# A change to a kernel

A Trainium2 kernel in Tile. Each change is traced through the code before it is run; then its result is given, and at the end why.

## The inputs

From the reference program:

~~~python
D_MODEL = 1024
BATCH = 1
SEQ = 512
DEPTH = 2
HEAD_DIM = 64
ROPE_THETA = 500000.0
ROT_DIMS = HEAD_DIM // 4
NORM_EPS = 1e-6
D_FF = 2816
Q_BLOCK = 128
MASK_BIG = 1e30
NSA_HEADS = 8
NSA_KV_GROUPS = 2
NSA_HPG = NSA_HEADS // NSA_KV_GROUPS
CMP_LEN = 32
CMP_STRIDE = 16
CMP_HIDDEN = 2 * HEAD_DIM
SEL_LEN = 64
SEL_TOPN = 16
SEL_LOCAL = 2
WIN_LEN = 512
DIL_HEADS = 8
DIL_PAIRS = ((128, 1), (512, 4), (2048, 16))
MLA_HEADS = 16
MLA_Q_RANK = 256
MLA_KV_RANK = 128
MLA_NOPE = 64
MLA_ROPE = 32
MLA_V = 64
NSA_Q_W = NSA_HEADS * HEAD_DIM
NSA_KV_W = NSA_KV_GROUPS * HEAD_DIM
NSA_GATE_W = 3 * NSA_HEADS
DIL_W = DIL_HEADS * HEAD_DIM
EVEN_IN_SPLITS = (NSA_Q_W,) + (NSA_KV_W,) * 6 + (NSA_GATE_W,) + (DIL_W,) * 3
EVEN_IN_W = sum(EVEN_IN_SPLITS)
EVEN_OUT_W = NSA_Q_W + DIL_W
MLA_IN_W = MLA_Q_RANK + MLA_KV_RANK + MLA_ROPE
N_EVEN = (DEPTH + 1) // 2
N_ODD = DEPTH // 2
CTX_LEN = 256
GRID_W = 64
N_MIXERS = 3
MIXER_POOL = 0
MIXER_ATTN = 1
MIXER_RET = 2
ATTN_HEADS = 8
def setup_inputs(seed=0):
    out = dict(first_inputs(seed))
    for name, value in second_inputs(seed + 1).items():
        if name != "x":
            out[name + "_2"] = value
    return out
def setup_inputs(seed=0):
    import zlib
    import numpy as np
    out = dict(_drawn_inputs(seed))
    spreads = {}
    factors = {'ffn1_norm': 4.299,
     'ffn2_norm': 4.75,
     'mix_norm': 6.912,
     'nsa_cmp_pos_k': 8.0,
     'nsa_cmp_pos_v': 2.686,
     'mla_q_norm': 8.0,
     'mla_kv_norm': 8.0,
     'final_norm': 2.759,
     'ctx_2': 5.181,
     'ada_b_2': 3.743,
     'pool_b_2': 8.0,
     'pool_scale_2': 3.966,
     'attn_q_gain_2': 8.0,
     'attn_k_gain_2': 8.0,
     'ffn_conv_b_2': 32.722}
    for name, (base, spread) in spreads.items():
        noise = np.random.default_rng([zlib.crc32(name.encode()), seed]).standard_normal(out[name].shape)
        drawn = base * np.exp(spread * noise) if base else spread * noise
        out[name] = jnp.asarray(drawn.astype(out[name].dtype))
    for name, factor in factors.items():
        out[name] = (out[name] * factor).astype(out[name].dtype)
    return out
~~~

## The kernel

This version passes the check below. Parts that the changes do not touch are left out, as marked.

~~~python
import math
from contextlib import ExitStack, contextmanager
import numpy as np
import concourse.bacc as bacc
import concourse.bass as bass
import concourse.tile as tile
from concourse import mybir
from concourse.bass_utils import run_bass_kernel_spmd
F32 = mybir.dt.float32
F32R = mybir.dt.float32r
BF = mybir.dt.bfloat16
I32 = mybir.dt.int32
AF = mybir.ActivationFunctionType
OP = mybir.AluOpType
AX = mybir.AxisListType
PSUM = bass.MemoryType.PSUM
D, S, C, FF = 1024, 512, 256, 2816
KD = D // 128
KF = FF // 128
NB = S // 128
EPS = 1e-6
# ... lines 22 to 31 left out
EV_W = tuple(sum(n for _, n in g) for g in EV_GROUPS)
def _rope_np(theta, pos, dims):
    inv = (np.float32(theta) ** (-np.arange(0, dims, 2, dtype=np.float32) / np.float32(dims))).astype(np.float32)
    ang = pos.astype(np.float32)[:, None] * inv[None, :]
    return np.cos(ang).astype(np.float32), np.sin(ang).astype(np.float32)
def _by_block(t):
    return np.ascontiguousarray(t.reshape(NB, 128, -1).transpose(1, 0, 2))
def constants():
# ... lines 40 to 42 left out
    c["ident"] = np.eye(128, dtype=f)
    c["causal"] = np.where(p[None, :] <= p[:, None], 0.0, NEG).astype(f)
    d = p[:, None] + 384 - np.arange(512)[None, :]
    cnt = ((d >= 0) & (d <= 128)).astype(int) + ((d >= 0) & (d % 4 == 0)) + ((d >= 0) & (d % 16 == 0))
    c["dil"] = np.where(cnt > 0, np.log(np.maximum(cnt, 1)) * 8.0, NEG).astype(f)
    t = np.arange(S)
    n = np.arange(32)
    ok = (16 * n[None, :] + 31 <= t[:, None]) & (n[None, :] < 31)
    c["cmpneg"] = _by_block(np.where(ok, 0.0, NEG).astype(f))
    c["cmpone"] = _by_block(ok.astype(f))
    co, si = _rope_np(500000.0, t, 16)
    c["ropep"] = _by_block(np.concatenate([co, co, -si, si], 1))
    co, si = _rope_np(500000.0, t, 32)
    c["ropem"] = _by_block(np.concatenate([co, co, -si, si], 1))
# ... lines 57 to 62 stand in the diff
            if e < w // 2:
                edge[g, 0, e] = w / (e + w // 2)
            u = 8 - e
            if u < w // 2:
                edge[g, 1, e] = w / (u + w // 2)
    c["edge"] = np.ascontiguousarray(np.broadcast_to(edge.reshape(1, 64), (128, 64)))
    return c
def _cols(v):
    return np.asarray(v).reshape(-1, 128).T
COLS = {}
def _pack_cols(a):
    parts, at = [], 0
    for name, v in a:
# ... lines 76 to 78 left out
        parts.append(m)
    return np.ascontiguousarray(np.concatenate(parts, 1))
def _ktiles(w):
    return w.reshape(w.shape[0] // 128, 128, w.shape[1])
def _up(wa, wb):
    k, n = wa.shape
    a = wa.reshape(KD, 128, n // 128, 128).transpose(2, 1, 0, 3)
    b = wb.reshape(KD, 128, n // 128, 128).transpose(2, 1, 0, 3)
    return np.ascontiguousarray(np.stack([a, b], 2)).reshape(n // 128, 128, 2048)
def _pairs(w, k0, k1):
    n = w.shape[1]
    t = w[k0 * 128:k1 * 128].reshape(k1 - k0, 128, n // 256, 2, 128).transpose(2, 1, 3, 0, 4)
    return np.ascontiguousarray(t).reshape(n // 256, 128, 2 * (k1 - k0) * 128)
def _down(w):
    out = np.zeros((12, 128, 2048), w.dtype)
    for i, (k0, k1) in enumerate(PARTS):
        out[4 * i:4 * i + 4, :, :2 * (k1 - k0) * 128] = _pairs(w, k0, k1)
    return out
def _rows(w, cuts):
    out = []
    for at, n in cuts:
        t = _ktiles(w)[:, :, at:at + n]
        out.append(t)
    t = np.concatenate(out, 2)
    k, _, n = t.shape
    h = k // 2
    return np.ascontiguousarray(t.reshape(2, h, 128, n).transpose(0, 2, 1, 3)).reshape(2, 128, h * n)
def pack(i):
# ... lines 107 to 109 left out
    o["xT"] = np.ascontiguousarray(i["x"][0].T.reshape(KD, 128, S).transpose(1, 0, 2))
    o["ctxT"] = np.ascontiguousarray(i["ctx_2"][0].T.reshape(KD, 128, C).transpose(1, 0, 2))
    up, dn = [], []
    for l in range(2):
        for b in (1, 2):
            up.append(_up(i[f"ffn{b}_w_gate"][l], i[f"ffn{b}_w_up"][l]))
            dn.append(_down(i[f"ffn{b}_w_down"][l]))
    for l in range(2):
        w = i["ffn_w_up_2"][l]
        up.append(_up(w[:, :FF], w[:, FF:]))
        dn.append(_down(i["ffn_w_down_2"][l]))
    o["up"] = np.stack(up)
    o["down"] = np.stack(dn)
    ev = np.zeros((12, 128, 2048), f)
    for g, cuts in enumerate(EV_GROUPS):
# ... lines 125 to 128 left out
    for n in "kv":
        o["cw1" + n] = np.ascontiguousarray(
            i[f"nsa_cmp_{n}_w1"][0].reshape(16, 128, 128).transpose(1, 0, 2)).reshape(128, 2048)
    w2k = i["nsa_cmp_k_w2"][0]
    o["cw2"] = np.ascontiguousarray(np.concatenate([w2k, w2k, i["nsa_cmp_v_w2"][0]], 1))
    o["mlain"] = _rows(i["mla_w_in"][0], ((0, 416),))
    wq = i["mla_w_uq"][0].reshape(2, 128, 4, 4, 96)
    wq = np.concatenate([wq[..., :64].reshape(2, 128, 4, 256), wq[..., 64:].reshape(2, 128, 4, 128)], 3)
    o["wuq"] = np.ascontiguousarray(wq.transpose(2, 1, 0, 3)).reshape(4, 128, 768)
    wk = i["mla_w_ukv"][0].reshape(128, 4, 4, 128)
    wk = np.concatenate([wk[..., :64].reshape(128, 4, 256), wk[..., 64:].reshape(128, 4, 256)], 2)
    o["wukv"] = np.ascontiguousarray(wk).reshape(128, 2048)
    o["mlaout"] = _pairs(i["mla_w_out"][0], 0, 8)
    wqkv = i["attn_w_qkv_2"][0]
# ... lines 143 to 149 stand in the diff
    cols = [("f1", i["ffn1_norm"]), ("f2", i["ffn2_norm"]), ("mix", i["mix_norm"]), ("fin", i["final_norm"]),
            ("nw", i["norm_w_2"]), ("pb", i["pool_b_2"]), ("psc", i["pool_scale_2"]), ("ab", i["ada_b_2"]),
            ("mq", i["mla_q_norm"]), ("mkv", i["mla_kv_norm"]),
            ("cw", i["ffn_conv_w_2"]), ("cb", i["ffn_conv_b_2"]), ("c", i["c_2"]), ("cc", i["c_ctx_2"]),
            ("posk", pk.T), ("posv", pv.T)]
    o["cols"] = _pack_cols(cols)
    o["gains"] = np.ascontiguousarray(np.concatenate([i["attn_q_gain_2"], i["attn_k_gain_2"]], 0).reshape(1, 256))
    return o
class Net:
    def __init__(self, tc, aps, ctx):
        self.tc, self.nc, self.a, self.ctx = tc, tc.nc, aps, ctx
        nc = self.nc
# ... lines 162 to 168 stand in the diff
            nc.sync.dma_start(t, aps["xT"][:, k])
            self.x.append(t)
        self.cols = self.cst.tile([128, aps["cols"].shape[1]], F32, name="cols")
        nc.scalar.dma_start(self.cols, aps["cols"])
        self.ident = self.cst.tile([128, 128], F32, name="ident")
        nc.scalar.dma_start(self.ident, aps["ident"])
        self.identr = self.cst.tile([128, 128], F32R, name="identr")
        nc.vector.tensor_copy(self.identr, self.ident)
        self.identb = self.cst.tile([128, 128], BF, name="identb")
        nc.vector.tensor_copy(self.identb, self.ident)
        causal = self.act.tile([128, 128], F32, name="causal", tag="dg", bufs=2)
# ... lines 180 to 182 left out
        self.ones = self.cst.tile([128, 128], F32, name="ones")
        nc.vector.memset(self.ones, 1.0)
        self.mean = self.cst.tile([128, 1], F32, name="mean")
        nc.vector.memset(self.mean, 1.0 / D)
    def col(self, name, i, n=1):
        at, w = COLS[name]
        assert i + n <= w
        return self.cols[:, at + i:at + i + n]
    @contextmanager
    def phase(self, name, **banks):
        with self.psum(name, **banks):
            with self.sbuf(name) as tp:
                yield tp
    @contextmanager
    def psum(self, name, **banks):
        with self.tc.tile_pool(name=name + "_ps", bufs=1, space=PSUM, reuse_waits="tile") as ps:
            self.ps, self.banks = ps, banks
            yield ps
    @contextmanager
    def sbuf(self, name):
        with self.tc.tile_pool(name=name + "_sb", bufs=1, reuse_waits="tile") as tp:
            self.tp = tp
            yield tp
    def bank(self, tag, name=None, dt=F32, n=512):
        return self.ps.tile([128, n], dt, name=name or tag, tag=tag, bufs=self.banks[tag])
    def tmp(self, tag, bufs, n=512, dt=F32, shape=None, name=None):
        return self.tp.tile(shape or [128, n], dt, name=name or tag, tag=tag, bufs=bufs)
    def raw(self, src, n=2048):
        t = self.wp.tile([128, 2048], F32, name="raw", tag="raw", bufs=2)
        self.nc.sync.dma_start(t[:, :n], src)
        return t
    def unit(self, src, n=2048, chunk=1024):
        nc = self.nc
        raw = self.raw(src, n)
        out = []
        for at in range(0, n, chunk):
            m = min(chunk, n - at)
            h = self.wp.tile([128, 1024], F32R, name="whi", tag="whi", bufs=3)
            l = self.wp.tile([128, 1024], F32R, name="wlo", tag="wlo", bufs=3)
            nc.scalar.copy(h[:, :m], raw[:, at:at + m])
            nc.vector.tensor_tensor(l[:, :m], raw[:, at:at + m], h[:, :m], op=OP.subtract)
            out.append((h, l))
        return out, chunk
    @staticmethod
    def blk(u, at, n=128):
        u, chunk = u
        h, l = u[at // chunk]
        at %= chunk
        assert at + n <= chunk
        return h[:, at:at + n], l[:, at:at + n]
    def mm3(self, ps, w, x, start, stop):
        mm = self.nc.tensor.matmul
        mm(ps, w[0], x[0], start=start, stop=False)
        mm(ps, w[0], x[1], start=False, stop=False)
        mm(ps, w[1], x[0], start=False, stop=stop)
    def split(self, h, l, src, scale=None):
# ... lines 239 to 245 left out
    def rsqrt(self, y, v, tmp):
        nc = self.nc
        nc.vector.tensor_scalar(tmp.bitcast(I32), v.bitcast(I32), 1, None, op0=OP.logical_shift_right)
        nc.vector.tensor_scalar(y.bitcast(I32), tmp.bitcast(I32), -1.0, float(0x5F3759DF), op0=OP.mult, op1=OP.add)
        for _ in range(3):
            nc.vector.tensor_tensor(tmp, y, y, op=OP.mult)
            nc.vector.scalar_tensor_tensor(tmp, tmp, -0.5, v, op0=OP.mult, op1=OP.mult)
            nc.vector.scalar_tensor_tensor(y, tmp, 1.5, y, op0=OP.add, op1=OP.mult)
    def pair(self, k):
        h = self.act.tile([128, S], F32R, name="xh", tag=f"xh{k}")
        l = self.act.tile([128, S], F32R, name="xl", tag=f"xl{k}")
        return h, l
    def squares(self, ss, k, src, scale=1.0):
        nc = self.nc
        if k == 0:
            nc.scalar.activation(ss, src, AF.Square, scale=scale)
        else:
            q = self.act.tile([128, S], F32, name="sq", tag="sq", bufs=2)
            n = src.shape[1]
            nc.scalar.activation(q[:, :n], src, AF.Square, scale=scale)
            nc.vector.tensor_tensor(ss, ss, q[:, :n], op=OP.add)
    def newss(self, n=S):
        t = self.act.tile([128, S], F32, name="ss", tag="ss", bufs=2)
        return t[:, :n]
    def scaled(self, g):
        xs, ss = [None] * KD, []
        def split(k):
            xs[k] = self.pair(k)
            self.split(*xs[k], self.x[k], g(k))
        def sq(k):
            if not ss:
                ss.append(self.newss())
            self.squares(ss[0], k, self.x[k])
        return (xs, ss), split, sq
    def meansq(self, ss, tag="ps", rows=D):
        nc = self.nc
        n = ss.shape[1] // 128
        ps = self.bank(tag, "pr")
        for b in range(n):
            nc.tensor.matmul(ps[:, b:b + 1], ss[:, b * 128:b * 128 + 128], self.mean, start=True, stop=True)
        v = self.act.tile([128, 16], F32, name="rv", tag="rv", bufs=4)
        return ps[:, 0:n], v, n
    def rnorm(self, ss, tag="ps"):
        nc = self.nc
        ps, v, n = self.meansq(ss, tag)
# ... lines 291 to 296 stand in the diff
        ps = self.bank(tag, "pR")
        for b in range(n):
            dg = self.act.tile([128, 128], F32, name="dg", tag="dg", bufs=2)
            nc.vector.tensor_scalar(dg, self.ident, r[:, b:b + 1], None, op0=OP.mult)
            nc.tensor.matmul(ps[:, b * 128:b * 128 + 128], self.ones, dg, start=True, stop=True)
        R = self.tmp(name, 1)
        nc.scalar.copy(R[:, :n * 128], ps[:, :n * 128])
        return R[:, :n * 128]
    def swiglu(self, f, op, after):
        nc = self.nc
        xs, ss = op
        with self.phase(f"ffn{f}", ps=8):
            R = None
            wait = []
            def evac(j, pg, pu):
                gt = self.tmp("gt", 3)
                nc.vector.tensor_tensor(gt, pg, R, op=OP.mult)
                nc.scalar.activation(gt, gt, AF.Silu)
                ut = self.tmp("ut", 3)
                nc.vector.tensor_tensor(ut, pu, R, op=OP.mult)
# ... lines 317 to 320 left out
                al.append((h, l))
            for i, (k0, k1) in enumerate(PARTS):
                al = []
                for j in range(k0, k1):
                    u = self.unit(self.a["up"][f, j])
                    pg, pu = self.bank("ps", "pg"), self.bank("ps", "pu")
                    for k in range(KD):
                        self.mm3(pg, self.blk(u, k * 128), xs[k], k == 0, k == KD - 1)
                    for k in range(KD):
                        self.mm3(pu, self.blk(u, 1024 + k * 128), xs[k], k == 0, k == KD - 1)
                    if j == 0:
                        r = self.rnorm(ss[0])
                        wait = [(j, pg, pu)]
                        continue
                    if j == 1:
                        R = self.spread(r)
# ... lines 337 to 340 left out
                for m2 in range(4):
                    u = self.unit(self.a["down"][f, 4 * i + m2, :, :2 * n * 128], 2 * n * 128)
                    for mm in range(2):
                        m = 2 * m2 + mm
                        ps = self.bank("ps", "pd")
                        for k in range(n):
                            self.mm3(ps, self.blk(u, (mm * n + k) * 128), al[k], k == 0, k == n - 1)
                        nc.vector.scalar_tensor_tensor(self.x[m], ps, 0.5, self.x[m], op0=OP.mult, op1=OP.add)
                        if i == 2:
# ... lines 350 to 358 stand in the diff
            u = self.unit(src[m2])
            for mm in range(2):
                m = 2 * m2 + mm
                ps = self.bank("s", "pd")
                for k in range(KD):
                    self.mm3(ps, self.blk(u, (mm * KD + k) * 128), moving[k], k == 0, k == KD - 1)
                g = 1.0 if gate is None else gate(m)
                nc.vector.scalar_tensor_tensor(self.x[m], ps, g, self.x[m], op0=OP.mult, op1=OP.add)
                for fn in after:
                    fn(m)
        for fn in late:
            for m in range(KD):
                fn(m)
    def rope(self, view, half, tab):
        nc = self.nc
        h = view.shape[1]
        w = 2 * half
# ... lines 376 to 380 left out
        nc.vector.tensor_tensor(u[:, :, 0:half], view[:, :, half:w], tb(w, w + half), op=OP.mult)
        nc.vector.tensor_tensor(u[:, :, half:w], view[:, :, 0:half], tb(w + half, 2 * w), op=OP.mult)
        nc.vector.tensor_tensor(view, t, u, op=OP.add)
    def project(self, units, n, xs, evac, nb=NB, tag="s"):
        ps = {}
        for half in range(2):
            u = self.unit(units[half], 4 * n, 2 * n)
            for b in range(nb):
                if half == 0:
                    ps[b] = self.bank(tag, "pj")
                for kk in range(4):
                    k = 4 * half + kk
                    x = xs[k]
                    xb = (x[0][:, b * 128:b * 128 + 128], x[1][:, b * 128:b * 128 + 128])
                    w = self.blk(u, kk * n, n)
                    self.mm3(ps[b][:, :n], xb, w, k == 0, k == KD - 1)
                if half == 1:
                    evac(b, ps[b])
    def units_attention(self, units, scale, skew=3):
# ... lines 400 to 461 left out
    def even(self, op, after, late):
        nc = self.nc
        a = self.a
        xs, ss = op
        SC = 0.125
        self.o = [None] * KD
        with self.phase("ev", s=4, t=2, o=2) as keep:
# ... lines 469 to 482 left out
            with self.sbuf("ev_a") as tp:
                r = None
                g0, g1 = {}, {}
# ... lines 486 to 698 left out
    def mla(self, op, after, late):
        nc = self.nc
        a = self.a
        xs, ss = op
        self.o = [None] * KD
        scale = 96.0 ** -0.5
        with self.phase("ml", s=4, t=2, o=2) as keep:
# ... lines 706 to 737 left out
            with self.sbuf("ml_b") as tp:
                tok, V, job = {}, {}, {}
# ... lines 740 to 764 left out
                def prep(p):
# ... lines 766 to 769 left out
                    for b in range(NB):
                        for w in range(2):
                            ps = self.bank("t", "tr", F32R)
# ... lines 773 to 777 left out
                            nc.scalar.copy(big[:, w, :, :, b * 128:b * 128 + 128],
                                           ps[0:96].rearrange("p (l h t) -> p l h t", l=2, h=2))
                    job[p] = big
                def qk(p, hh):
                    def fn(s, i, n):
                        big = job[p]
                        qb = slice(i * 128, i * 128 + 128)
                        mm = nc.tensor.matmul
                        mm(s[:, :n], big[:, 0, 0, hh, qb], big[:, 1, 0, hh, :n], start=True, stop=False)
                        mm(s[:, :n], big[:, 0, 1, hh, qb], big[:, 1, 0, hh, :n], start=False, stop=False)
                        mm(s[:, :n], big[:, 0, 0, hh, qb], big[:, 1, 1, hh, :n], start=False, stop=False)
                        mm(s[:, qb], self.identb, self.maskb, start=False, stop=True)
                    return fn
                units = []
                for p in range(8):
                    for i in range(NB):
                        for hh in range(2):
                            h4 = 2 * (p % 2) + hh
                            units.append(dict(
# ... lines 797 to 802 left out
                self.units_attention(units, scale)
            self.residual(a["mlaout"], self.o, after, late)
    def silu_small(self, dst, src):
        nc = self.nc
        nc.scalar.activation(dst, src, AF.Silu)
    def ada_setup(self, pool):
        nc = self.nc
        self.sc = [self.cst.tile([128, KD], F32, name=f"silu{i}") for i in range(2)]
# ... lines 811 to 824 stand in the diff
                    if k == 0:
# ... lines 826 to 839 stand in the diff
        nc = self.nc
        t = self.cst.tile([128, KD], F32, name=name)
        nc.vector.scalar_tensor_tensor(t, self.mod[i][:, 8 * j:8 * j + 8], 1.0, self.col("nw", l * KD, KD),
                                       op0=OP.add, op1=OP.mult)
        if extra is not None:
            nc.vector.tensor_tensor(t, t, extra, op=OP.mult)
        return lambda k: t[:, k:k + 1]
# ... lines 847 to 853 stand in the diff
        nc.vector.tensor_tensor(dst[1], xr, dst[0], op=OP.subtract)
    def cpair(self, k):
        return [self.cp.tile([128, C], F32R, name=f"c{n}", tag=f"c{n}{k}") for n in "hl"]
    def pool_operand(self, k, x, R, A, sh, dst):
# ... lines 858 to 873 stand in the diff
            at = (2 * g + e) * 8
            nc.vector.tensor_tensor(s[:, lo:lo + 8], s[:, lo:lo + 8], self.edge[:, at:at + 8], op=OP.mult)
        nc.vector.scalar_tensor_tensor(s[:, :n], s[:, :n], 1.0 / w, hp[:, 8:n + 8], op0=OP.mult, op1=OP.subtract)
        self.split(dst[0], dst[1], s[:, :n])
    def pool_out(self, ops, n, sg, bsg, resid, after):
        nc = self.nc
        u = self.unit(self.a["poolw"])
# ... lines 881 to 888 stand in the diff
                fn(m)
    def pool_gains(self, name, i):
        nc = self.nc
        t = self.cst.tile([128, 2, KD], F32, name=name)
        nc.vector.tensor_tensor(t[:, 0], self.mod[i][:, 16:24], self.col("psc", 0, KD), op=OP.mult)
        nc.vector.tensor_tensor(t[:, 1], t[:, 0], self.col("pb", 0, KD), op=OP.mult)
        return (lambda m: t[:, 0, m:m + 1]), (lambda m: t[:, 1, m:m + 1])
    def ssq(self, src):
        ss = []
        def sq(k):
            if not ss:
                n = src[k].shape[1]
                ss.append(self.newss() if n == S else self.cp.tile([128, n], F32, name="css", tag="css", bufs=2))
            self.squares(ss[0], k, src[k])
        return ss, sq
    def conv_ffn(self, l, streams, after):
        nc = self.nc
        with self.phase(f"cf{l}", ps=8):
            W = sum(st["n"] for st in streams)
            def conv(ps, n, m, dst):
                nc.scalar.activation(dst, ps[:, :n], AF.Identity, bias=self.col("cb", 44 * l + m),
                                     scale=self.col("cw", (3 * l + 1) * 44 + m))
                nc.vector.scalar_tensor_tensor(dst[:, 1:n], ps[:, 0:n - 1], self.col("cw", 3 * l * 44 + m),
                                               dst[:, 1:n], op0=OP.mult, op1=OP.add)
                nc.vector.scalar_tensor_tensor(dst[:, 0:n - 1], ps[:, 1:n], self.col("cw", (3 * l + 2) * 44 + m),
                                               dst[:, 0:n - 1], op0=OP.mult, op1=OP.add)
            for i, (k0, k1) in enumerate(PARTS):
                al = []
                for j in range(k0, k1):
                    u = self.unit(self.a["up"][4 + l, j])
                    ca, cv = self.tmp("ca", 2, W), self.tmp("cv", 2, W)
                    at = 0
                    for st in streams:
                        n, xs = st["n"], st["xs"]
                        pa, pv = self.bank("ps", "pa"), self.bank("ps", "pv")
                        for p, o in ((pa, 0), (pv, 1024)):
                            for k in range(KD):
                                self.mm3(p[:, :n], self.blk(u, o + k * 128), xs[k], k == 0, k == KD - 1)
                        conv(pa, n, j, ca[:, at:at + n])
# ... lines 928 to 932 left out
                    lo = self.tmp("al", 10, W, dt=F32R)
                    self.split(h, lo, ca)
                    al.append((h, lo))
                n2 = k1 - k0
                for m2 in range(4):
                    u = self.unit(self.a["down"][4 + l, 4 * i + m2, :, :2 * n2 * 128], 2 * n2 * 128)
                    for mm in range(2):
                        m = 2 * m2 + mm
                        at = 0
                        for st in streams:
                            n = st["n"]
                            ps = self.bank("ps", "pd")
                            for k in range(n2):
                                mov = tuple(t[:, at:at + n] for t in al[k])
                                self.mm3(ps[:, :n], self.blk(u, (mm * n2 + k) * 128), mov, k == 0, k == n2 - 1)
                            at += n
                            nc.vector.scalar_tensor_tensor(st["res"][m], ps[:, :n], st["gate"](m), st["res"][m],
                                                           op0=OP.mult, op1=OP.add)
# ... lines 951 to 1024 stand in the diff
                for k in range(KD):
                    hc.append(self.cpair(k))
                    self.modulate(hc[k], ctx[k], R, cg3(k), self.mods(3, 0)(k))
                R = self.spread(self.rnorm(xs_[0]))
                hx = []
                for k in range(KD):
                    hx.append(self.pair(k))
                    self.modulate(hx[k], self.x[k], R, x3(k), self.mods(2, 0)(k))
            xs_, sq = self.ssq(self.x)
            self.attend(hx, hc, (sq,))
            if self.stop == 9:
                return
            with self.phase("fn", ps=8):
                R = self.spread(self.rnorm(xs_[0]))
                hx = []
                for k in range(KD):
                    hx.append(self.pair(k))
                    self.modulate(hx[k], self.x[k], R, x4(k), self.mods(2, 3)(k))
            def out(m):
                nc.sync.dma_start(a["out_0_dram"][:, m], self.x[m])
            self.conv_ffn(1, [dict(n=S, xs=hx, res=self.x, gate=self.mods(2, 5), after=(out,))], ())
    def axial(self, view, tab):
# ... lines 1047 to 1058 left out
        nc.vector.tensor_tensor(view, t, u, op=OP.add)
    def head_norm(self, tiles, h, gain):
# ... lines 1061 to 1063 left out
        for b, t in enumerate(tiles):
            sq = self.tmp("hsq", 2)
# ... lines 1066 to 1074 left out
    def attend(self, hx, hc, after):
        nc = self.nc
        a = self.a
        scale = 128.0 ** -0.5
        self.o = [None] * KD
        NK = S + C
        with self.sbuf("at") as keep, ExitStack() as self.ctx2:
# ... lines 1082 to 1096 left out
            with self.psum("ata", s=6, t=2):
# ... lines 1098 to 1115 left out
                qpool = self.ctx2.enter_context(self.tc.tile_pool(name="atq", bufs=1, reuse_waits="tile"))
                QT = [[qpool.tile([128, 4, S], F32R, name=f"QTa{g}{i}") for i in range(2)] for g in range(2)]
                with self.sbuf("ata"):
# ... lines 1119 to 1125 left out
                    def evq(g):
                        def fn(b, ps):
                            qt[g, b] = self.tmp("qt", 5)
                            nc.scalar.copy(qt[g, b], ps)
# ... lines 1130 to 1140 left out
            with self.psum("atb", s=2, t=2, o=2), self.sbuf("atb") as tp:
# ... lines 1142 to 1169 left out
                def values(u):
# ... lines 1171 to 1175 left out
                    for j in range(6):
                        v = tuple(z[:, 128 * g:128 * g + 128] for z in VT[j])
                        self.mm3(ob, v, tuple(z[:, j] for z in u["pt"]), j == 0, j == 5)
                    if i == 3:
                        self.store(h)(self.obank)
                units = [dict(h=h, i=i) for h in range(8) for i in range(NB)]
# ... lines 1182 to 1190 left out
            with self.psum("atc", s=8):
                self.residual(a["awo"], self.o, after, (), gate=self.mods(2, 2))
def emit(tc, aps, stop=None):
    with ExitStack() as ctx:
        net = Net(tc, aps, ctx)
        net.stop = stop
        nc = tc.nc
        def norm(name, l):
            return lambda k: net.col(name, l * KD + k)
        op, f, q = net.scaled(norm("f1", 0))
# ... lines 1201 to 1203 left out
        net.ada_setup(None)
        def steps(op):
            nxt, f, q = net.scaled(norm("mix", 0))
            yield net.swiglu(0, op, (f, q))
            op = nxt
            nxt, f, q = net.scaled(norm("f2", 0))
            yield net.even(op, (q,), (f,))
            op = nxt
            nxt, f, q = net.scaled(norm("f1", 1))
            yield net.swiglu(1, op, (f, q))
            op = nxt
            nxt, f, q = net.scaled(norm("mix", 1))
            yield net.swiglu(2, op, (f, q))
            op = nxt
# ... lines 1218 to 1231 stand in the diff
        if stop is not None:
            for k in range(KD):
                nc.sync.dma_start(aps["out_0_dram"][:, k], net.x[k])
def kernel(**inputs):
    arrays = pack(inputs)
    nc = bacc.Bacc("TRN2", target_bir_lowering=False, num_devices=1)
    aps = {}
    for name, v in arrays.items():
        aps[name] = nc.dram_tensor(name, v.shape, mybir.dt.from_np(v.dtype), kind="ExternalInput").ap()
    aps["out_0_dram"] = nc.dram_tensor("out_0_dram", (128, KD, S), F32, kind="ExternalOutput").ap()
# ... lines 1242 to 1245 left out
    return np.ascontiguousarray(y.transpose(2, 1, 0)).reshape(1, S, D)
~~~

## The check

Each version is built for the chip and then run in the instruction-level simulator with its race detector on. The run must end, and the outputs must be finite and agree with the reference within bounds. A version can fail by a data race, a semaphore race, a deadlock, NaN or inf, wrong values, a read of memory that it has not written, or a refusal by the build. The simulator fills memory that was never written with NaN and refuses most reads of bytes that still belong to an earlier tile. Tile gives a tile its slot at its first write; tiles of one tag take their slots in the order in which the code first writes them, while other ready work may be reordered; a deadlock over slots is found when the kernel is built. The race detector takes semaphore waits and drains, with what follows from them, as order. Queue order serves between TensorE's matmuls and transposes, except in the row-tile case below; on another engine it does not order a compute instruction's write after an earlier compute instruction's read, whatever the distance. It also counts as data races, when nothing orders them, two engines on one PSUM bank and 32-partition quadrant, reads included; two matmuls from different row tiles of one tiling mode into one bank and quadrant; and two Pool instructions in which different Q7 cores both read or both write the same 16 partitions, the cores being counted from each operand's start partition. A wait on an engine's compute instruction covers its earlier compute instructions. Most reads of SBUF or PSUM bytes last written under another tensor's name are refused, padding included.

## Change 1, to the kernel above

~~~diff
--- before.py
+++ after.py
@@ -57,6 +57,14 @@
     cr, sr = _rope_np(10000.0, t // 64, 64)
     cc, sc = _rope_np(10000.0, t % 64, 64)
     c["ropea"] = _by_block(np.concatenate([cr, cr, cc, cc, -sr, sr, -sc, sc], 1))
+    band = np.zeros((4, 3, 128, 144), f)
+    for g, w in enumerate((2, 4, 8, 16)):
+        lo, hi = np.clip(t - w // 2, 0, S), np.clip(t + w // 2, 0, S)
+        full = ((t[:, None] >= lo[None, :]) & (t[:, None] < hi[None, :])) / (hi - lo)[None, :].astype(f) - np.eye(S)
+        for v, b in enumerate((0, 1, 3)):
+            a, z = max(0, 128 * b - 8), min(S, 128 * b + 136)
+            band[g, v, :, :z - a] = full[128 * b:128 * b + 128, a:z]
+    c["band"] = np.ascontiguousarray(band.transpose(2, 0, 1, 3)).reshape(128, 12 * 144)
     edge = np.ones((4, 2, 8), f)
     for g, w in enumerate((2, 4, 8, 16)):
         for e in range(8):
@@ -143,7 +151,7 @@
     o["aqkv"] = np.stack([_rows(wqkv, ((at, 512),)) for at in (1024, 0, 512)]).reshape(6, 128, 2048)
     o["awo"] = _pairs(i["attn_w_o_2"][0], 0, 8)
     o["poolw"] = np.ascontiguousarray(
-        i["pool_w_2"][0].reshape(4, 2, 128, 2, 128).transpose(2, 0, 3, 1, 4)).reshape(128, 2048)
+        i["pool_w_2"][0].reshape(4, 2, 128, 256).transpose(2, 0, 1, 3)).reshape(128, 2048)
     aw = i["ada_w_2"].reshape(2, KD, 128, 24, 256).transpose(0, 3, 2, 1, 4)
     o["adaw"] = np.ascontiguousarray(aw).reshape(2, 24, 128, 2048)
     pk, pv = (i[f"nsa_cmp_pos_{n}"][0].reshape(16, 2, 64).transpose(1, 2, 0).reshape(128, 16) for n in "kv")
@@ -162,7 +170,7 @@
         self.cst = ctx.enter_context(tc.tile_pool(name="cst", bufs=1))
         self.wp = ctx.enter_context(tc.tile_pool(name="wp", bufs=1))
         self.act = ctx.enter_context(tc.tile_pool(name="act", bufs=1))
-        self.extra = []
+        self.extra, self.later, self.ticks, self.every = [], [], 0, 2
         self.x = []
         for k in range(KD):
             t = self.cst.tile([128, S], F32, name=f"x{k}")
@@ -291,6 +299,16 @@
         nc.vector.tensor_scalar(v[:, 0:n], ps, EPS, None, op0=OP.add)
         self.rsqrt(v[:, 4:4 + n], v[:, 0:n], v[:, 8:8 + n])
         return v[:, 4:4 + n]
+    def roots(self, ss, ss2):
+        nc = self.nc
+        r1 = self.rnorm(ss)
+        ps, v, n = self.meansq(ss2)
+        nc.vector.tensor_tensor(v[:, 0:n], ps, r1, op=OP.mult)
+        nc.vector.tensor_tensor(v[:, 0:n], v[:, 0:n], r1, op=OP.mult)
+        nc.vector.tensor_scalar(v[:, 0:n], v[:, 0:n], EPS, None, op0=OP.add)
+        self.rsqrt(v[:, 4:4 + n], v[:, 0:n], v[:, 8:8 + n])
+        nc.vector.tensor_tensor(v[:, 12:12 + n], v[:, 4:4 + n], r1, op=OP.mult)
+        return r1, v[:, 12:12 + n]
     def spread(self, r, tag="ps", name="R"):
         nc = self.nc
         n = r.shape[1]
@@ -350,9 +368,18 @@
                             for fn in after:
                                 fn(m)
                     self.tick()
+            self.flush()
     def tick(self):
-        if self.extra:
-            self.extra.pop(0)()
+        self.ticks += 1
+        if self.ticks % self.every == 0:
+            self.flush()
+            if self.extra:
+                self.later = [fn() for fn in self.extra.pop(0)]
+    def flush(self):
+        for fn in self.later:
+            if fn is not None:
+                fn()
+        self.later = []
     def residual(self, src, moving, after, late, gate=None):
         nc = self.nc
         for m2 in range(4):
@@ -811,14 +838,14 @@
         for i, n in enumerate(("c", "cc")):
             nc.scalar.activation(self.sc[i], self.col(n, 0, KD), AF.Silu)
         self.mod = [self.cst.tile([128, 48], F32, name=f"mod{i}") for i in range(4)]
-        def job(l, j):
+        accs = {}
+        def gather(l, j):
             raw = self.tmp("adaw", 1, 2048)
             nc.sync.dma_start(raw, self.a["adaw"][l, j])
-            ps = None
             for c in range(2):
                 if l == 1 and c == 1 and j >= 8:
                     continue
-                acc = self.tmp("adaacc", 2, 256)
+                acc = accs[l, j, c] = self.tmp("adaacc", 3, 256)
                 for k in range(KD):
                     w = raw[:, 256 * k:256 * k + 256]
                     s = self.sc[c][:, k:k + 1]
@@ -826,14 +853,21 @@
                         nc.vector.tensor_scalar(acc, w, s, None, op0=OP.mult)
                     else:
                         nc.vector.scalar_tensor_tensor(acc, w, s, acc, op0=OP.mult, op1=OP.add)
-                if ps is None:
-                    ps = self.bank("ps", "pa")
+        def total(l, j):
+            ps = self.bank("ps", "pa")
+            for c in range(2):
+                if (l, j, c) not in accs:
+                    continue
+                acc = accs[l, j, c]
                 for i in range(2):
                     nc.tensor.matmul(ps[:, 2 * c + i:2 * c + i + 1], acc[:, 128 * i:128 * i + 128],
                                      self.ones[:, 0:1], start=True, stop=True)
                 nc.vector.tensor_tensor(self.mod[2 * l + c][:, 2 * j:2 * j + 2], ps[:, 2 * c:2 * c + 2],
                                         self.col("ab", 48 * l + 2 * j, 2), op=OP.add)
-        self.extra = [lambda l=l, j=j: job(l, j) for l in range(2) for j in range(24)]
+        def job(l, j):
+            gather(l, j)
+            return lambda: total(l, j)
+        self.extra += [[lambda l=l, j=j: job(l, j)] for l in range(2) for j in range(24)]
     def mods(self, i, j):
         return lambda k: self.mod[i][:, 8 * j + k:8 * j + k + 1]
     def gain(self, name, l, j, i, extra=None):
@@ -847,7 +881,7 @@
     def modulate(self, dst, x, R, A, sh):
         nc = self.nc
         n = x.shape[1]
-        xr = self.tmp("xr", 2)[:, :n]
+        xr = self.tmp("xr", 2, n)
         nc.vector.tensor_tensor(xr, x, R, op=OP.mult)
         nc.scalar.activation(dst[0], xr, AF.Identity, bias=sh, scale=A)
         nc.vector.tensor_scalar(xr, xr, A, sh, op0=OP.mult, op1=OP.add)
@@ -858,16 +892,16 @@
         nc = self.nc
         n = x.shape[1]
         g, w = k // 2, 2 << (k // 2)
-        hp = self.tmp("hp", 3, S + 16)[:, :n + 16]
+        hp = self.tmp("hp", 3, n + 16)
         nc.gpsimd.memset(hp[:, 0:8], 0.0)
         nc.gpsimd.memset(hp[:, n + 8:n + 16], 0.0)
-        xr = self.tmp("xr", 2)[:, :n]
+        xr = self.tmp("xr", 2, n)
         nc.vector.tensor_tensor(xr, x, R, op=OP.mult)
         nc.vector.tensor_scalar(hp[:, 8:n + 8], xr, A, sh, op0=OP.mult, op1=OP.add)
         s, j0, d = hp, 8 - w // 2, 1
         while d < w:
             m = n + w - 2 * d
-            t = self.tmp("win", 3, S + 16)
+            t = self.tmp("win", 3, n + 16)
             nc.vector.tensor_tensor(t[:, :m], s[:, j0:j0 + m], s[:, j0 + d:j0 + d + m], op=OP.add)
             s, j0, d = t, 0, 2 * d
         for e, lo in ((0, 0), (1, n - 8)):
@@ -881,8 +915,8 @@
         for m in range(KD):
             ps = self.bank("ps", "pp")
             for k in range(2):
-                self.mm3(ps[:, :n], self.blk(u, (m * 2 + k) * 128), ops[m // 2 * 2 + k], k == 0, k == 1)
-            t = self.tmp("xr", 2)[:, :n]
+                self.mm3(ps[:, :n], self.blk(u, ((m // 2 * 2 + k) * 2 + m % 2) * 128), ops[m // 2 * 2 + k], k == 0, k == 1)
+            t = self.tmp("xr", 2, n)
             nc.scalar.activation(t, ps[:, :n], AF.Identity, bias=bsg(m), scale=sg(m))
             nc.vector.tensor_tensor(resid[m], resid[m], t, op=OP.add)
             for fn in after:
@@ -951,74 +985,129 @@
                             if i == 2:
                                 for fn in st["after"]:
                                     fn(m)
-    def second(self, fin):
+    def context(self):
         nc = self.nc
         a = self.a
-        with ExitStack() as self.cps:
-            cp = self.cps.enter_context(self.tc.tile_pool(name="second", bufs=1, reuse_waits="tile", side="right"))
-            self.cp = cp
+        self.cps = ExitStack()
+        self.cp = cp = self.cps.enter_context(
+            self.tc.tile_pool(name="second", bufs=1, reuse_waits="tile", side="right"))
+        self.ctx_tiles = ctx = [cp.tile([128, C], F32, name=f"ctx{k}") for k in range(KD)]
+        self.edge = cp.tile([128, 64], F32, name="edge")
+        self.hc = hc = [None] * KD
+        box = {}
+        def load():
+            for k in range(KD):
+                nc.sync.dma_start(ctx[k], a["ctxT"][:, k])
+            nc.sync.dma_start(self.edge, a["edge"])
+            box["g1"] = self.gain("cg1", 0, 1, 1)
+            box["g2"] = self.gain("cg2", 1, 4, 1)
+            box["sg"] = self.pool_gains("csg", 1)
+        def stats():
+            cs, sq = self.ssq(ctx)
+            for k in range(KD):
+                sq(k)
+            box["ss"] = cs[0]
+        def root():
+            box["r"] = self.rnorm(box["ss"])
+        def wide():
+            box["R"] = self.spread(box["r"], name="Rc")
+            box["ops"] = []
+        def operand(k):
+            box["ops"].append(self.cpair(k))
+            self.pool_operand(k, ctx[k], box["R"], box["g1"](k), self.mods(1, 0)(k), box["ops"][k])
+        def mix():
+            self.pool_out(box["ops"], C, *box["sg"], ctx, ())
+        def mod(k):
+            hc[k] = self.cpair(k)
+            self.modulate(hc[k], ctx[k], box["R"], box["g2"](k), self.mods(1, 3)(k))
+        def shift():
+            w = self.raw(a["poolw"])
+            ps = [self.bank("ps", "psh") for _ in range(2)]
+            for g in range(4):
+                for k in range(2):
+                    nc.tensor.matmul(ps[g // 2][0:1, 256 * (g % 2):256 * (g % 2) + 256], self.mods(0, 0)(2 * g + k),
+                                     w[:, (2 * g + k) * 256:(2 * g + k) * 256 + 256], start=k == 0, stop=k == 1)
+            row = self.tmp("shrow", 1, 1024)
+            for i in range(2):
+                nc.scalar.copy(row[0:1, 512 * i:512 * i + 512], ps[i][0:1])
+            box["row"] = row
+        def shift2():
+            self.shw = cp.tile([128, 1024], F32, name="shw")
+            for i in range(2):
+                ps = self.bank("ps", "psb")
+                nc.tensor.matmul(ps, self.ones[0:1, :], box["row"][0:1, 512 * i:512 * i + 512], start=True, stop=True)
+                nc.scalar.copy(self.shw[:, 512 * i:512 * i + 512], ps)
+        self.extra = [[load], [stats], [root], [wide]]
+        self.extra += [[lambda k=k: operand(k)] for k in range(KD)]
+        self.extra += [[mix], [stats], [root], [wide]]
+        self.extra += [[lambda k=k: mod(k), lambda k=k: mod(k + 1)] for k in range(0, KD, 2)]
+        self.extra += [[shift], [shift2]]
+    def second(self, op, fin):
+        nc = self.nc
+        a = self.a
+        assert not self.extra
+        if True:
+            xa, ss1 = op
+            ctx, hc = self.ctx_tiles, self.hc
             gf = self.col("fin", 0, KD)
-            ctx = []
-            for k in range(KD):
-                t = cp.tile([128, C], F32, name=f"ctx{k}")
-                nc.scalar.dma_start(t, a["ctxT"][:, k])
-                ctx.append(t)
-            self.edge = cp.tile([128, 64], F32, name="edge")
-            nc.scalar.dma_start(self.edge, a["edge"])
-            cg1 = self.gain("cg1", 0, 1, 1)
-            cg2 = self.gain("cg2", 1, 4, 1)
             cg3 = self.gain("cg3", 2, 1, 3)
-            x1 = self.gain("xg1", 0, 1, 0, gf)
             x2 = self.gain("xg2", 1, 4, 0)
             x3 = self.gain("xg3", 2, 1, 2)
             x4 = self.gain("xg4", 3, 4, 2)
-            xsg = self.pool_gains("xsg", 0)
-            csg = self.pool_gains("csg", 1)
-            with self.phase("pool", ps=8):
-                cs, sq = self.ssq(ctx)
-                for k in range(KD):
-                    sq(k)
-                R = self.spread(self.rnorm(cs[0]))
-                ops = []
-                for k in range(KD):
-                    ops.append(self.cpair(k))
-                    self.pool_operand(k, ctx[k], R, cg1(k), self.mods(1, 0)(k), ops[k])
-                cs, sq = self.ssq(ctx)
-                self.pool_out(ops, C, *csg, ctx, (sq,))
-                R = self.spread(self.rnorm(cs[0]))
-                hc = []
-                for k in range(KD):
-                    hc.append(self.cpair(k))
-                    self.modulate(hc[k], ctx[k], R, cg2(k), self.mods(1, 3)(k))
-                r1 = self.rnorm(fin[0][0])
-                ps, v, n = self.meansq(fin[1][0])
-                nc.vector.tensor_tensor(v[:, 0:4], ps, r1, op=OP.mult)
-                nc.vector.tensor_tensor(v[:, 0:4], v[:, 0:4], r1, op=OP.mult)
-                nc.vector.tensor_scalar(v[:, 0:4], v[:, 0:4], EPS, None, op0=OP.add)
-                self.rsqrt(v[:, 4:8], v[:, 0:4], v[:, 8:12])
-                nc.vector.tensor_tensor(v[:, 12:16], v[:, 4:8], r1, op=OP.mult)
-                R12 = self.spread(v[:, 12:16])
+            sg, bsg = self.pool_gains("xsg", 0)
+            with self.phase("pool", ps=8) as tp:
+                band = tp.tile([128, 12, 144], F32, name="band")
+                nc.scalar.dma_start(band, a["band"].rearrange("p (v n) -> p v n", v=12))
+                u = self.unit(a["poolw"])
+                zt = [tp.tile([128, 1024], F32, name=f"z{b}") for b in range(NB)]
+                r1 = None
+                for half in range(2):
+                    zp = [self.bank("ps", "pz") for _ in range(NB)]
+                    for g in (2 * half, 2 * half + 1):
+                        for b in range(NB):
+                            for k in range(2):
+                                x = tuple(t[:, b * 128:b * 128 + 128] for t in xa[2 * g + k])
+                                self.mm3(zp[b][:, 256 * (g % 2):256 * (g % 2) + 256], x,
+                                         self.blk(u, (2 * g + k) * 256, 256), k == 0, k == 1)
+                    if half == 0:
+                        for b in range(NB):
+                            nc.scalar.copy(zt[b][:, 0:512], zp[b])
+                r1, v = self.roots(ss1[0], fin[0])
+                for half, z in ((0, zt), (1, zp)):
+                    for b in range(NB):
+                        nc.vector.scalar_tensor_tensor(zt[b][:, 512 * half:512 * half + 512], z[b][:, 0:512], v[:, b:b + 1],
+                                                       self.shw[:, 512 * half:512 * half + 512],
+                                                       op0=OP.mult, op1=OP.add)
                 R1 = self.spread(r1, name="Rb")
-                ops = []
-                for k in range(KD):
-                    ops.append(self.pair(k))
-                    self.pool_operand(k, self.x[k], R12, x1(k), self.mods(0, 0)(k), ops[k])
-                    nc.vector.scalar_tensor_tensor(self.x[k], self.x[k], gf[:, k:k + 1], R1, op0=OP.mult, op1=OP.mult)
                 xs_, sq = self.ssq(self.x)
-                self.pool_out(ops, S, *xsg, self.x, (sq,))
+                y = []
+                for m in range(KD):
+                    t = self.tmp("xr", 2)
+                    nc.vector.tensor_tensor(t, self.x[m], R1, op=OP.mult)
+                    nc.scalar.activation(self.x[m], t, AF.Identity, bias=bsg(m), scale=gf[:, m:m + 1])
+                    ps = self.bank("ps", "pp")
+                    parts = [(b, 128 * b, 128 * b + 128) for b in range(NB)]
+                    parts += [(b, 128 * b + 128, 128 * b + 136) for b in range(NB - 1)]
+                    parts += [(b, 128 * b - 8, 128 * b) for b in range(1, NB)]
+                    for i, (b, lo, hi) in enumerate(parts):
+                        vr, o = 3 * (m // 2) + (0, 1, 1, 2)[b], max(0, 128 * b - 8)
+                        nc.tensor.matmul(ps[:, lo:hi], zt[b][:, 128 * m:128 * m + 128], band[:, vr, lo - o:hi - o],
+                                         start=i == 0, stop=i == len(parts) - 1)
+                    nc.vector.scalar_tensor_tensor(self.x[m], ps, sg(m), self.x[m], op0=OP.mult, op1=OP.add)
+                    sq(m)
                 R = self.spread(self.rnorm(xs_[0]))
                 hx = []
                 for k in range(KD):
                     hx.append(self.pair(k))
                     self.modulate(hx[k], self.x[k], R, x2(k), self.mods(0, 3)(k))
             if self.stop == 7:
-                return
+                return self.cps.close()
             cs, csq = self.ssq(ctx)
             xs_, xsq = self.ssq(self.x)
             self.conv_ffn(0, [dict(n=C, xs=hc, res=ctx, gate=self.mods(1, 5), after=(csq,)),
                               dict(n=S, xs=hx, res=self.x, gate=self.mods(0, 5), after=(xsq,))], ())
             if self.stop == 8:
-                return
+                return self.cps.close()
             with self.phase("an", ps=8):
                 R = self.spread(self.rnorm(cs[0]))
                 hc = []
@@ -1218,14 +1307,17 @@
             nxt, f, q = net.scaled(norm("f2", 1))
             yield net.mla(op, (q,), (f,))
             op = nxt
-            s1, q1 = net.ssq(net.x)
+            net.context()
+            net.every = 1
+            gx = net.gain("xg1", 0, 1, 0, net.col("fin", 0, KD))
+            nxt, f, q = net.scaled(gx)
             s2 = []
             def q2(k):
                 if not s2:
                     s2.append(net.newss())
                 net.squares(s2[0], k, net.x[k], net.col("fin", k))
-            yield net.swiglu(3, op, (q1, q2))
-            yield net.second((s1, s2))
+            yield net.swiglu(3, op, (f, q, q2))
+            yield net.second(nxt, s2)
         for i, _ in enumerate(steps(op)):
             if stop is not None and i + 1 >= min(stop, 7):
                 break
~~~

### Trace

1. Hunks in order.
   - Constants: new `band` array, `[128, 12*144]`.
   - `poolw`: repacked so that block (g,k) is 256 wide.
   - `Net`: adds `later`, `ticks`, `every=2`.
   - `roots`: new, on two `rv` tiles and two banks.
   - `tick`/`flush`: jobs pop every second tick and their second halves run later. A flush closes each swiglu phase.
   - `ada_setup`: splits into `gather` and `total`, with `adaacc` at 3 slots.
   - `modulate`, `pool_operand`, `pool_out`: tiles sized by n, new `poolw` index.
   - `context`: opens pool `second` early and queues the context stream in swiglu 3.
   - `second`: projects first, then pools by band matmuls.
   - `emit`: `every=1`, `gx`, and a new operand and statistics chain.

2. Are deferred `adaacc` tiles overwritten before `total` reads them? One gather writes at most two. The next popping tick calls `self.flush()` before `extra.pop(0)`, so both matmul readers are traced before the next pair is written. With 3 slots the first new tile takes the free one and the second waits for readers already issued. The last job of a phase is flushed inside `with self.phase`, where `self.ps` is still that phase's pool. Closed by that indentation.

3. Do the queues drain? There are 48 ada jobs and 4+8+4+4+2 = 22 context steps.
   - The printed down loop gives 3*4 = 12 ticks a swiglu. With only those, swiglu 0 to 2 would give 36 ticks and 18 jobs, swiglu 3 would end at 12 of 22, and `assert not self.extra` would fail in `second`.
   - Lines 337 to 340, at the end of the up loop's body, are left out. A tick there for j = 1..21 would give 33 a swiglu: 99 ticks, 49 pops for 48 jobs, then 33 for 22.
   - The constants fit that count, but the deciding line is unseen. This stays a residual risk and no finding.

4. Context jobs. `load` writes all 8 `ctx` tiles, `edge` and the gains before `stats` or a later job reads them. `root` then `wide` keep `box["r"]` in an `rv` tile for one tick. There are four slots, and swiglu's own rnorm at j == 0 comes before any down tick. `operand(k)` takes `ch{k}`/`cl{k}`. `mod(k)` takes the same single slots only after `mix` has issued its readers, so slot order holds. The lambdas bind `k=k`. These jobs return None, which `flush` skips.

5. `shift`: the stationary is `mods(0,0)(2g+k)`, `[128,1]`, and the moving is raw fp32, 256 wide, giving `ps[g//2][0:1, ...]`. Group g=1 starts in g=0's bank, and its start clears bits but not data. Group 0 is complete by then, so nothing is lost. ScalarE copies row 0 out. `shift2` uses K=1 with `ones[0:1,:]` and fills all of `shw` before `second`. Only `row[0:1]`, which was written, is read.

6. `poolw` index: `(4,2,128,256).transpose(2,0,1,3)` puts (g,k) at (2g+k)*256. `pool_out` for m=3, k=1 gives ((2+1)*2+1)*128 = 896 = 3*256+128, which is right. In `second`, g=3, k=1 starts at 1792, or 768 within its chunk, and 768+256 = 1024 satisfies the `blk` assertion.

7. Projection banks. Half 0 takes four `ps` slots and half 1 the other four. Within a bank, g even finishes both k before g odd starts. `roots` asks for a ninth and a tenth bank, which are half-0 slots read out by `nc.scalar.copy(zt[b][:, 0:512], zp[b])`. That copy depends on nothing later, so no slot cycle forms. Half 1 is read straight from `zp` with a single PSUM tensor input. The half-0 pass works in place on `zt` at the same addresses.

8. Band values. The source rows are block b. A source s reaches outputs from s-w/2+1 to s+w/2, at most 8 past either edge.
   - b=0 stores 0..135, b=1 stores 120..263, b=3 stores 376..511. b=2 reuses variant 1 with o=248, and its counts are interior.
   - For b=2, the right part 384..391 reads columns 136..143; the left part 248..255 reads 0..7. For b=3, the left part 376..383 reads 0..7 of variant 2.
   - Widths stay within 144. Division by hi-lo matches the old edge factor, and minus eye matches the old subtraction of `hp`.

9. Band accumulation. Part i=0 writes columns 0:128 with start. Per the Trainium skill's PSUM page, that clears the bits of the whole 2 KiB bank on the quadrants written. Parts 1 to 3 find clear bits on 128:512 and overwrite. The six 8-column parts then find set bits and add. Every column is written before the STT reads `ps`. One group, one bank, all on TensorE with 128 rows, so queue order serves.

10. Algebra. `gx` = norm weight * (1+scale) * final gain, and the tokens are scaled by v = r1*r2 after projection. Shift@W is added before the band, as the old shift stood before pooling. `roots` repeats the former r1*r1*ps+EPS. `self.x` is then x*R1*gf+bsg+sg*ps, the old sum. The `ss` tag has two slots: q and q2 fill them after swiglu's early rnorm has read the old one, and both are read in `roots` before `sq(0)` of the new chain writes.

11. Operand reuse: `f` writes `xh{k}` in part i == 2, after all up matmuls on the old pair have been traced. `hx` takes those slots after the projection. Each waits on readers already issued.

12. Space in `conv_ffn(0)`, where `shw` is new.
    - cst: x 16384, cols 603*4 padded 2432, small tiles about 3300.
    - wp: 16384+12288+12288 = 40960.
    - act: 32768+4096+4096+256+1024 = 42240.
    - second: 8192+256+16384+2048+4096 = 30976.
    - phase: ca and cv 12288, al 30720, and if `h` also has 10 slots, 30720.
    - Sum about 209,980 B against about 212,800. It fits under that assumption, since line 932 is left out. Swiglu 3 adds Rc, xr, hp, win and shrow, 14720 B, onto a phase whose `al` slots are not printed, so its total cannot be formed.

13. Closing of `cps`: only the stop 7 and 8 paths close it in print. The full path must close it in the left-out part of `attend`, where an attribute named `self.cps` was already reachable. The printed lines do not decide this.

14. Weighing: no printed line gives a race, a stale read or a wrong value. The riskiest new access is the start=False band write onto columns 128:512, closed by the bank-wide clear of part 0. Left over are the build questions of tick count and SBUF room. The forecast is a pass, with a build refusal as the likeliest alternative.

Verdict before the run: it passes the check (chance of passing: 73 in 100).

### Result

The version passed the check.

## Why change 1 passed

A near version deadlocked:

~~~text
DeadlockException: Deadlock detected!
Tile raw_18441 (needed by I-18442, InstDMACopy from kernel.py::220) is waiting for a slot of tag 'raw' (without tag= or offset=, a tile's tag is its name) of pool 'wp' (bufs=2); all of that tag's slots are held by raw_18181, raw_18311.
Tile pr_17797 (needed by I-17798, InstMatmult from kernel.py::293) is waiting for a slot of tag 'ps' of pool 'pool_ps' (bufs=8); all of that tag's slots are held by pz_17693, pz_17694, pz_17695, pz_17696, pz_17745, pz_17746, pz_17747, pz_17748.
[cut]
~~~

From that version to this one:

~~~diff
--- before.py
+++ after.py
@@ -1071,10 +1071,10 @@
                                          self.blk(u, (2 * g + k) * 256, 256), k == 0, k == 1)
                     if half == 0:
-                        zp0 = zp
+                        for b in range(NB):
+                            nc.scalar.copy(zt[b][:, 0:512], zp[b])
                 r1, v = self.roots(ss1[0], fin[0])
-                n = 0
-                for half, z in enumerate((zp0, zp)):
+                for half, z in ((0, zt), (1, zp)):
                     for b in range(NB):
-                        nc.vector.scalar_tensor_tensor(zt[b][:, 512 * half:512 * half + 512], z[b], v[:, b:b + 1],
+                        nc.vector.scalar_tensor_tensor(zt[b][:, 512 * half:512 * half + 512], z[b][:, 0:512], v[:, b:b + 1],
                                                        self.shw[:, 512 * half:512 * half + 512],
                                                        op0=OP.mult, op1=OP.add)
@@ -1087,9 +1087,11 @@
                     nc.scalar.activation(self.x[m], t, AF.Identity, bias=bsg(m), scale=gf[:, m:m + 1])
                     ps = self.bank("ps", "pp")
-                    for b in range(NB):
-                        lo, hi = max(0, 128 * b - 8), min(S, 128 * b + 136)
-                        vr = (0, 1, 1, 2)[b]
-                        nc.tensor.matmul(ps[:, lo:hi], zt[b][:, 128 * m:128 * m + 128],
-                                         band[:, 3 * (m // 2) + vr, 0:hi - lo], start=b == 0, stop=b == NB - 1)
+                    parts = [(b, 128 * b, 128 * b + 128) for b in range(NB)]
+                    parts += [(b, 128 * b + 128, 128 * b + 136) for b in range(NB - 1)]
+                    parts += [(b, 128 * b - 8, 128 * b) for b in range(1, NB)]
+                    for i, (b, lo, hi) in enumerate(parts):
+                        vr, o = 3 * (m // 2) + (0, 1, 1, 2)[b], max(0, 128 * b - 8)
+                        nc.tensor.matmul(ps[:, lo:hi], zt[b][:, 128 * m:128 * m + 128], band[:, vr, lo - o:hi - o],
+                                         start=i == 0, stop=i == len(parts) - 1)
                     nc.vector.scalar_tensor_tensor(self.x[m], ps, sg(m), self.x[m], op0=OP.mult, op1=OP.add)
                     sq(m)
~~~

The easiest place to break was the bank budget around `roots`. Phase `pool` has `ps=8`. The two passes of `zp = [self.bank("ps", "pz") for _ in range(NB)]` take 4 + 4 = 8 banks, and `roots` then needs a ninth for `pr`. Its results `v` feed the `scalar_tensor_tensor` that reads the projections.

In the near version `zp0 = zp` left half 0 in PSUM, so all eight banks had readers that needed `v`, and `v` needed a bank. The message shows this: `pr_17797` waits while eight `pz` tiles, `pz_17693` to `pz_17748`, hold every slot. The `raw_18441` wait is likely a follow-on: later weight loads whose consumers sit behind the stuck work.

Here `nc.scalar.copy(zt[b][:, 0:512], zp[b])` depends only on half 0's matmuls. It frees four banks before `roots`, which takes two, and `z` for half 0 is then `zt`. The rule, that a slot is free only after its tile's readers, comes from the message and Tile's slot handling.

The near diff also split the band matmuls into pieces that each only overwrite or only add. Whether the overlapping form would have failed is not run; by the Trainium skill's PSUM page, written bits act element by element along the columns.

On a chip. No chip run of this version is shown, and a pass in the simulator leaves that open.

The trace in hindsight. The forecast was right, and step 7 decided it: it counted eight `pz` banks, named the ninth and tenth, and closed the cycle with the copy that the near version lacked. Step 9 gave the sound reason for the band group.

One figure is off. Step 12 says "Sum about 209,980 B", but its own terms (16384, 2432, 3300, 40960, 42240, 30976, 12288, 30720, 30720) add to 210,020. That is still under about 212,800, so its conclusion stands.

Step 3 (ticks in left-out lines), step 12 (slots of `h`, small tiles) and step 13 (closing of `cps`) rested on unseen lines. The pass settles that `assert not self.extra` held and that the build found room; it does not show how those lines do it.

To carry over. When a change computes a factor after the matmuls it will scale, count the PSUM slots those results hold and check that the factor's own bank request can be met by a free slot or by a reader that does not need the factor.
